# A change to a kernel

A Trainium2 kernel in raw Bass. Each change is traced through the code before it is run; then its result is given, and at the end why.

## The inputs

From the reference program:

~~~python
D_MODEL = 1024
BATCH = 1
SEQ = 512
DEPTH = 1
HEAD_DIM = 64
ROPE_THETA = 10000.0
RMS_EPS = 1e-6
NEG_INF = -1e30
Q_BLOCK = 64
A_HEADS = 8
IDX_HEADS = 8
IDX_DIM = 32
DSA_TOPK_MAX = 256
B_HEADS = 8
B_KV_HEADS = 2
B_GROUP = B_HEADS // B_KV_HEADS
CMP_LEN = 32
CMP_STRIDE = 16
CMP_HIDDEN = 128
SLC_LEN = 64
SLC_TOPN = 16
WINDOW = 512
N_GROUPS = 4
EXPERTS_PER_GROUP = 8
N_EXPERTS = N_GROUPS * EXPERTS_PER_GROUP
TOP_K_INNER = 2
D_EXPERT = 256
MOE_BLOCK = 256
IN_SPLITS = (A_HEADS * HEAD_DIM, HEAD_DIM, HEAD_DIM, IDX_HEADS * IDX_DIM, IDX_DIM, IDX_HEADS,
             B_HEADS * HEAD_DIM, 6 * B_KV_HEADS * HEAD_DIM, 3 * B_HEADS, D_MODEL, D_MODEL)
IN_WIDTH = sum(IN_SPLITS)
SPLIT_POINTS = tuple(int(v) for v in np.cumsum(IN_SPLITS)[:-1])
N_HEADS = 8
QK_NOPE_DIM = 128
QK_ROPE_DIM = 64
V_HEAD_DIM = 128
Q_LORA_RANK = 3 * D_MODEL // 8
KV_LORA_RANK = D_MODEL // 4
Q_BLOCK_2 = 128
CONV_CHANNELS = D_MODEL
CONV_WIDTH = 31
D_FF = 4 * D_MODEL
N_BRANCHES = 2
def setup_inputs(seed=0):
    out = dict(first_inputs(seed))
    for name, value in second_inputs(seed + 1).items():
        if name != "x":
            out[name + "_2"] = value
    for name, value in third_inputs(seed + 2).items():
        if name != "x":
            out[name + "_3"] = value
    return out
def setup_inputs(seed=0):
    import zlib
    import numpy as np
    out = dict(_drawn_inputs(seed))
    spreads = {}
    factors = {'b_group': 8.0, 'fox_bf_3': 4.84}
    for name, (base, spread) in spreads.items():
        noise = np.random.default_rng([zlib.crc32(name.encode()), seed]).standard_normal(out[name].shape)
        drawn = base * np.exp(spread * noise) if base else spread * noise
        out[name] = jnp.asarray(drawn.astype(out[name].dtype))
    for name, factor in factors.items():
        out[name] = (out[name] * factor).astype(out[name].dtype)
    return out
~~~

## The kernel

This version passes the check below. Parts that the changes do not touch are left out, as marked.

~~~python
from collections import deque
from contextlib import ExitStack
import numpy as np
import concourse.bass as bass
from concourse import mybir
ALU = mybir.AluOpType
ACT = mybir.ActivationFunctionType
F32 = mybir.dt.float32
F32R = mybir.dt.float32r
U32 = mybir.dt.uint32
I32 = mybir.dt.int32
AX = mybir.AxisListType.X
P = 128
L = 512
D = 1024
NT = 4
# ... lines 17 to 75 left out
        self.sem, self.n, self.at = sem, 0, {}
# ... lines 77 to 89 left out
        self.go, self.own, self.ends, self.name = engine, own, ends, name
        self.passed, self.last, self.tile = {}, None, 0
    def wait_ge(self, sem, val):
        if val and self.passed.get(sem, 0) < val:
            self.passed[sem] = val
            self.go.wait_ge(sem, val)
    def inc(self, signal, key=None, by=1):
        signal.n += by
        if key is not None:
            assert signal.at.get(key, signal.n) == signal.n, key
            signal.at[key] = signal.n
        self.last = (signal.sem, signal.n)
        return signal.sem, by
# ... lines 103 to 108 left out
        self.slot, self.pieces, self.before, self.freed, self.also = slot, pieces, before, None, []
class Norm:
    def __init__(self, tag, K, n, acc, ring, root, bank):
        self.tag, self.K, self.n, self.acc, self.ring, self.root, self.bank = tag, K, n, acc, ring, root, bank
    def square(self, k):
        return self.acc if k == 0 else self.ring[(k - 1) % len(self.ring)]
def build(nc, a, out):
    with ExitStack() as ctx:
# ... lines 117 to 124 left out
        KB = 1024
        RBASE = (nc.sbuf_base + 31) // 32 * 32
        sb("region", [P, 42 * KB + 8])
        def at(name, off, shape, dt=F32):
# ... lines 129 to 138 left out
        ps = [ctx.enter_context(nc.psum_tensor(f"ps{i}", [P, 512], F32)) for i in range(8)]
        tm = [sb(f"t{i}", [P, 512]) for i in range(8)]
# ... lines 141 to 144 left out
        eps, r2, eidi = col[:, 0:1], col[:, 4:8], col[:, 8:25].bitcast(I32)
# ... lines 146 to 160 left out
        mm, tp = signal("s_mm"), signal("s_tp")
        ev, hi, own_a = signal("s_ev"), signal("s_hi"), signal("s_act")
        dv, lo, own_v = signal("s_dv"), signal("s_lo"), signal("s_dve")
# ... lines 164 to 177 left out
        ident, ones = C("ident"), C("ones")
        sw64, sw32 = C("swap64"), C("swap32")
        def vcol(name, k):
            return vec[:, VCOL[name] + k:VCOL[name] + k + 1]
# ... lines 182 to 189 left out
        def columns(slot, w, cols, K=8):
# ... lines 191 to 201 left out
        def tile(s, v, K, ring=(0, 1, 2)):
# ... lines 203 to 206 left out
        def stream(slot, w, cols, K=8, ring=(0, 1, 2)):
# ... lines 208 to 213 left out
        def pair_of(t):
            K, n = tiles[t][2], tiles[t][1].shape[2]
            return [b[:, 0:K * n].rearrange("p (k n) -> p k n", k=K) for b in pair[tiles[t][3]]]
        def act_hi(e, upto):
            while e.tile <= min(upto, e.tile_end):
# ... lines 219 to 222 left out
                A_(e).activation(pair_of(t)[0], tiles[t][1], ACT.Copy).then_inc(*e.inc(hi, ("hi", t)))
                e.tile += 1
        def dve_lo(e, upto):
            while e.tile <= min(upto, e.tile_end):
# ... lines 227 to 229 left out
                e.go.tensor_tensor(p[1], tiles[t][1], p[0].bitcast(F32), ALU.subtract).then_inc(*e.inc(lo, ("lo", t)))
# ... lines 231 to 233 left out
        def pe_tile(e, t, bank, src, arrived=None):
            e.wait_ge(*lo(("lo", t)))
            p, K = pair_of(t), tiles[t][2]
            for k in range(K):
                high, low = (s[k] if isinstance(s, list) else s[:, k, :] for s in src[0:2])
                if arrived is not None:
                    e.wait_ge(*arrived(k))
                e.go.matmul(bank, p[0][:, k, :], high, start=k == 0, stop=False)
                e.go.matmul(bank, p[0][:, k, :], low, start=False, stop=False)
                i = e.go.matmul(bank, p[1][:, k, :], high, start=False, stop=k == K - 1)
            i.then_inc(*e.inc(mm, ("tile", t)))
# ... lines 245 to 255 left out
        def turns(e, items, key):
            for dst, src in items:
                k = src.shape[0]
                i = e.go.transpose(dst, src, ident[0:k, 0:k])
            i.then_inc(*e.inc(tp, key))
        def act_square(e, N, k, src):
            if k > len(N.ring):
                e.wait_ge(*dv((N.tag, "add", k - len(N.ring))))
            e.go.activation(N.square(k)[:], src, ACT.Square).then_inc(*e.inc(ev, (N.tag, "sq", k)))
        def dve_fold(e, N, k):
            e.wait_ge(*ev((N.tag, "sq", k)))
            if k > 1:
                e.wait_ge(*dv((N.tag, "add", k - 1)))
            e.go.tensor_tensor(N.acc[:], N.acc[:], N.square(k)[:], ALU.add).then_inc(*e.inc(dv, (N.tag, "add", k)))
        def pe_sum(e, N):
            e.wait_ge(*dv((N.tag, "add", N.K - 1)))
            products_at(e, [(N.bank[:, i:i + 1], N.acc[:, P * i:P * i + P], ones[:, 0:1]) for i in range(NT)], (N.tag, "sum"))
        def act_root(e, N):
            e.wait_ge(*mm((N.tag, "sum")))
            e.wait_ge(*dv("eps"))
            e.go.activation(N.root, N.bank[:, 0:NT], ACT.Sqrt, bias=eps, scale=1.0 / N.n).then_inc(*e.inc(ev, (N.tag, "root")))
        def dve_recip(e, N):
            e.wait_ge(*ev((N.tag, "root")))
            e.go.reciprocal(N.root, N.root).then_inc(*e.inc(dv, (N.tag, "recip")))
        def pe_spread(e, N):
            e.wait_ge(*dv((N.tag, "recip")))
            items = []
            for i in range(NT):
# ... lines 284 to 289 stand in the diff
        c1 = 6.28125
        c2 = float(int((TWO - c1) * 2 ** 21) / 2 ** 21)
        c3 = float(TWO - c1 - c2)
        def dve_angles(e, tag, w, pos, ang, kk):
            o = CCOL["invf"][0]
            e.go.tensor_scalar(ang, pos, con[:, o + w:o + w + 1], None, ALU.mult).then_inc(*e.inc(own_v))
            e.wait_ge(*e.last)
            for j, shift in ((0, 0.25), (1, 0.0)):
# ... lines 298 to 300 left out
                e.go.tensor_scalar(kk, kk, 12582912.0, 12582912.0, ALU.add, ALU.subtract).then_inc(*e.inc(own_v))
# ... lines 302 to 344 left out
        first = [(sA, wA, P * m, P, None, "rope", qa[:, m, :]) for m in range(4)]
        first += [(sB, wB, 0, P, None, "rope", ka)]
        first += [(sB, wB, 192 + P * m, P, None, "rope32", qi[:, m, :]) for m in range(2)]
        first += [(sB, wB, 128, 64, i, "copy", va[:, i, :]) for i in range(NT)]
# ... lines 349 to 374 left out
        def p1_act(e):
# ... lines 376 to 381 left out
            for g in range(NG):
# ... lines 383 to 393 left out
                if kind == "gates":
                    i = first[g][4]
                    e.go.activation(dst, b[:, 0:128], ACT.Copy).then_inc(*e.inc(own_a))
                    e.go.activation(gi[:, i, 24:32], b[:, 152:160], ACT.Copy).then_inc(*e.inc(own_a))
                    e.go.activation(gi[:, i, 0:24], b[:, 128:152], ACT.Sigmoid).then_inc(*e.inc(ev, ("p1", g)))
                elif g < 4 or kind == "both":
                    e.go.activation(dst, b[:, 0:n], ACT.Copy, scale=-0.125).then_inc(*e.inc(ev, ("p1", g)))
                else:
                    e.go.activation(dst, b[:, 0:n], ACT.Copy).then_inc(*e.inc(ev, ("p1", g)))
# ... lines 403 to 410 left out
        def p1_dve(e):
            e.go.memset(eps, 1e-6).then_inc(*e.inc(dv, "eps"))
# ... lines 413 to 490 left out
        def cmp_pe(e):
# ... lines 492 to 503 left out
            for which in range(2):
                e.wait_ge(*ev(("row", which)))
# ... lines 506 to 515 left out
        def cmp_act(e):
            for which in range(2):
                e.wait_ge(*mm(("row", which)))
                e.go.activation(pe_row[0:1, which, :], ps[3 * which][0:1, 0:128], ACT.Copy).then_inc(*e.inc(ev, ("row", which)))
            for which in range(2):
                e.wait_ge(*mm(("col", which)))
                e.go.activation(pe_b[:, which, 0:1], ps[3 * which + 2][:, 0:1], ACT.Copy).then_inc(*e.inc(own_a))
# ... lines 523 to 525 left out
            for which in range(2):
                for g in range(2):
                    e.wait_ge(*mm(("cmp", which, g)))
                    b = ps[6 + g] if which == 0 else ps[g]
                    if which == 0:
                        e.go.activation(kc[:, g, 0:31], b[:, 0:31], ACT.Copy).then_inc(*e.inc(ev, ("cmp", which, g)))
                    else:
                        e.go.activation(vc[0:31, g, :], b[0:31, 0:64], ACT.Copy).then_inc(*e.inc(ev, ("cmp", which, g)))
        class Turns:
# ... lines 535 to 552 left out
            def take(self, e, key, dst, src):
# ... lines 554 to 556 left out
                else:
                    e.go.activation(dst, src, ACT.Copy).then_inc(*e.inc(ev, ("take", key)))
# ... lines 559 to 721 left out
        def att1_act(e):
            e.tile_end = gate_t[15]
            e.wait_ge(*dv(("roped", len(turned_) - 1)))
            for t in range(LAST):
                if t < NU:
# ... lines 727 to 731 left out
                    if kind == "c":
                        e.go.activation(sv_of(t), sv_of(t), ACT.Exp, scale=-1.0).then_inc(*e.inc(ev, ("exp", t)))
# ... lines 734 to 738 left out
                if sc:
# ... lines 740 to 742 left out
                    e.wait_ge(*dv(("acc", k - 1)))
                    e.go.activation(tm[6][:, 0:n], turns1.bank(("sc", k))[:, 0:n], ACT.Relu).then_inc(*e.inc(ev, ("relu", k)))
                if t < 4:
                    for k in (2 * t, 2 * t + 1):
                        e.go.activation(hpE[0][:, k, :], h[:, k, :], ACT.Copy).then_inc(*e.inc(ev, ("hpE", k)))
# ... lines 748 to 750 left out
                if m is not None and s == 4:
# ... lines 752 to 755 left out
                    e.go.activation(gates1[m], ps[7][:], ACT.Copy).then_inc(*e.inc(ev, ("gate", m)))
                    if m + 2 < 16:
                        act_hi(e, gate_t[m + 2])
        def att1_dve(e):
            e.tile_end = gate_t[15]
            side = side0 = sel = None
            for t in range(LAST):
# ... lines 763 to 786 left out
                if t < NU and ni < NT:
                    n, acc = P * (ni + 1), work[ni % 2]
# ... lines 789 to 793 left out
                            e.go.tensor_scalar(acc[:, 0:n], tm[6][:, 0:n], wcol, None, ALU.mult).then_inc(*e.inc(dv, ("acc", k)))
# ... lines 795 to 807 left out
                if t < NU and t % PER == 0 and t // PER:
                    i = t // PER
                    n, acc = P * (i + 1), work[i % 2]
# ... lines 811 to 819 left out
                    e.go.tensor_reduce(S[:, 0:8], sv, AX, ALU.add).then_inc(*e.inc(dv, ("sum", 4 * i)))
# ... lines 821 to 869 left out
        def merge_pe(e, M, src, then=None):
# ... lines 871 to 876 left out
                pe_tile(e, M.wy[m], ps[3 + m % 3][:], M.parts, (lambda k: dv((M.tag, "low", k))) if m == 0 else None)
# ... lines 878 to 898 left out
        def merge_dve(e, M, then=None):
# ... lines 900 to 924 left out
        def split_act(e, pairs_, src, tag, arrived=None):
# ... lines 926 to 955 left out
        def mixE_act(e):
# ... lines 957 to 960 left out
            for w_ in range(2):
                for k in range(4):
                    e.wait_ge(*turns1.taken(("turn", NT - 1, w_ == 0)))
                    e.go.activation(brE[w_][0][k], brE[w_][2][:, k, :], ACT.Copy).then_inc(*e.inc(ev, ("brE", w_, k)))
# ... lines 965 to 967 left out
            def high(k):
                e.wait_ge(*dv(("mE", k)))
                e.wait_ge(*mm(("tile", gate_t[15])))
                e.go.activation(hpE[0][:, k, :], merged1[:, k, :], ACT.Copy).then_inc(*e.inc(ev, ("hpE2", k)))
# ... lines 972 to 987 left out
        def grown(e, k):
            e.go.activation(h[:, k, :], x[:, k, :], ACT.Copy, scale=vcol("norm_ffn", k)).then_inc(*e.inc(ev, ("h2", k)))
        def mixE_dve(e):
            e.tile_end = E_END - 1
            for w_ in range(2):
                e.wait_ge(*tp(("turn", NT - 1, w_ == 1)))
            def low(k):
                e.wait_ge(*ev(("hpE2", k)))
                e.go.tensor_tensor(hpE[1][:, k, :], merged1[:, k, :], hpE[0][:, k, :].bitcast(F32), ALU.subtract
                                   ).then_inc(*e.inc(dv, ("hpE2", k)))
# ... lines 998 to 1003 left out
            for m in range(8):
# ... lines 1005 to 1007 left out
                e.go.tensor_scalar(lw[:, m, :], lw[:, m, :], vcol("norm_ffn", m), None, ALU.mult).then_inc(*e.inc(dv, ("lw", m)))
# ... lines 1009 to 1027 left out
        def mixE_pe(e):
            for w_ in (False, True):
                e.wait_ge(*turns1.taken(("turn", NT - 1, w_)))
# ... lines 1031 to 1046 left out
        HALF, NMAIN, NB = 64, 16, 24
# ... lines 1048 to 1076 left out
        def route_sp(e):
# ... lines 1078 to 1082 left out
            e.go.dma_start(lb[:, 0:4], bass.AP(tensor=bg.tensor, offset=bg.offset, ap=[[0, P], [1, 4]])).then_inc(*e.inc(in_l, None, 16))
            e.go.dma_start(lb[:, 4:36], bass.AP(tensor=be.tensor, offset=be.offset, ap=[[0, P], [1, 32]])).then_inc(*e.inc(in_l, "l", 16))
# ... lines 1085 to 1089 left out
        def tokens_sp(e):
            e.wait_ge(*dv(("yE", 15)))
            src = a["tokens"]
            e.go.dma_start(tokens, bass.AP(tensor=src.tensor, offset=src.offset, ap=[[0, P], [1, 512]])).then_inc(*e.inc(in_tok, "tok", 16))
        def route_pe(e):
            def row(j):
# ... lines 1096 to 1098 left out
                if j >= 4:
                    e.wait_ge(*ev(("row", *rows_[j - 4])))
# ... lines 1101 to 1120 left out
        def route_act(e):
            e.wait_ge(*mm("logits"))
            e.go.activation(lgT[0:36, :], ps[6][0:36, :], ACT.Copy).then_inc(*e.inc(ev, "lgT"))
            e.wait_ge(*mm(("n2", "sum")))
            e.wait_ge(*dv("eps"))
            e.go.activation(r2, ps[7][:, 0:4], ACT.Sqrt, bias=eps, scale=1.0 / D).then_inc(*e.inc(ev, ("n2", "root")))
            grown(e, 7)
            e.wait_ge(*dv(("n2", "recip")))
            for i in range(NT):
                for c in range(2):
                    e.wait_ge(*tp(("row", i, c)))
                    e.go.activation(rowb[i][:, 512 * c:512 * c + 512], ps[row_nth[i, c] % 4][:], ACT.Copy, scale=r2[:, i:i + 1]
                                    ).then_inc(*e.inc(ev, ("row", i, c)))
                e.wait_ge(*e.last)
                e.go.dma_start(d_h[P * i:P * i + P, :], rowb[i]).then_inc(*e.inc(out_row[i], "row", 16))
            for k in range(2):
                e.wait_ge(*mm(("slots", k)))
                e.go.activation(slot_of[k][:], ps[6 + k][:], ACT.Copy).then_inc(*e.inc(ev, ("slots", k)))
# ... lines 1139 to 1142 left out
            for k in range(2):
                e.wait_ge(*mm(("wrow", k)))
                e.go.activation(weight_of[k][:], ps[4 + k][:], ACT.Copy).then_inc(*e.inc(ev, ("wrow", k)))
        def route_dve(e):
# ... lines 1147 to 1153 left out
            e.wait_ge(*ev(("n2", "root")))
# ... lines 1155 to 1201 left out
            g.tensor_reduce(posf[:, :, 0], ru, AX, ALU.add).then_inc(*e.inc(own_v))
# ... lines 1203 to 1345 left out
        def moe_act(e, b0, b1):
# ... lines 1347 to 1352 left out
            def high(bb):
                for c in range(2):
                    e.wait_ge(*mm(("dn", bb, c)))
                    e.wait_ge(*mm(("cb", bb - 1, 7)))
                    e.go.activation(yo_hi[:, 512 * c:512 * c + 512], ps[6 + c][:], ACT.Copy).then_inc(*e.inc(ev, ("y", bb, c)))
            turned_x(b0)
            for bb in range(b0, b1):
# ... lines 1360 to 1363 left out
                e.go.activation(tm[bb % 2][:, 256:512], ps[2][:, 0:256], ACT.Copy).then_inc(*e.inc(ev, ("g", bb)))
# ... lines 1365 to 1369 left out
        def moe_dve(e, b0, b1):
            def low(bb):
                for c in range(2):
                    e.wait_ge(*ev(("y", bb, c)))
                    h_ = slice(512 * c, 512 * c + 512)
                    e.go.tensor_tensor(yo_lo[:, h_], ps[6 + c][:], yo_hi[:, h_].bitcast(F32), ALU.subtract).then_inc(*e.inc(dv, ("y", bb, c)))
# ... lines 1376 to 1387 left out
            for bb in range(b0, b1):
# ... lines 1389 to 1401 left out
                low(bb)
# ... lines 1403 to 1410 left out
        def pos2_sp(e):
            e.wait_ge(*dv(("n2", "recip")))
            src = a["positions_2"]
            e.go.dma_start(posi2, bass.AP(tensor=src.tensor, offset=src.offset, ap=[[0, P], [1, 512]])
# ... lines 1415 to 1425 left out
            e.passed = seen
        n3 = Norm("n3", 8, D, tm[0], tm[1:3], roots[0], ps[6])
        n4 = Norm("n4", 8, D, tm[4], tm[1:3], roots[1], ps[7])
        def back_act(e):
            for k in range(8):
# ... lines 1431 to 1446 stand in the diff
                dve_fold(e, n3, k)
            dve_recip(e, n3)
            dve_row(e, n3)
# ... lines 1450 to 1458 stand in the diff
        room = Room(arena, ARENA)
        cv, oT = room(8, 512), room(8, 512)
        room.top += 4096
        hb2 = [[room(512) for _ in range(4)] for _ in range(2)]
# ... lines 1463 to 1467 left out
        hpN = (at("hpb_hi", 64 * KB, [P, 8, 512], F32R), at("hpb_lo", 112 * KB, [P, 8, 512], F32R))
        K0 = len(slabs)
        MOE_END = mm, ("dn", NB - 1, 1)
# ... lines 1471 to 1488 left out
        for s in range(K0, K1):
            if slabs[s].before is None:
# ... lines 1491 to 1502 left out
        def p2_pe(e):
            for d in range(8):
                e.wait_ge(*dv(("xm", NB - 1, d)))
            for g in range(5):
                pe_tile(e, qk_t[g], ps[g][:], hpN, (lambda k: dv(("hpN", k))) if g == 0 else None)
            pe_sum(e, n_q)
            pe_tile(e, qk_t[5], ps[5][0:64, :], hpN)
            pe_sum(e, n_kv)
            e.wait_ge(*ev(("p2", 0)))
            pe_tile(e, fill_t[0], ps[0][:], hpN)
            pe_spread(e, n_q)
            pe_spread(e, n_kv)
            e.wait_ge(*ev(("p2", 5)))
            products(e, ps[4][0:64, :], [(sw64[0:64, 0:64], tm[7][0:64, :])], "swkr")
            for j in range(1, P2_FILL):
                e.wait_ge(*ev(("p2", j)))
                pe_tile(e, fill_t[j], ps[j][:], hpN)
        def p2_act(e):
# ... lines 1521 to 1524 left out
            for g in range(6):
                e.wait_ge(*mm(("tile", qk_t[g])))
                if g < 5:
                    N, k = (n_q, g) if g < 3 else (n_kv, g - 3)
                    e.go.activation(qk_dst[g], ps[g][:], ACT.Copy).then_inc(*e.inc(own_a))
                    act_square(e, N, k, ps[g][:])
                    ev.at["p2", g] = ev.at[N.tag, "sq", k]
                else:
                    e.go.activation(qk_dst[g], ps[g][0:64, :], ACT.Copy).then_inc(*e.inc(ev, ("p2", g)))
# ... lines 1534 to 1539 left out
        def fill_act(e, j):
            if j % 2 == 0:
                e.wait_ge(*mm(("tile", fill_t[j])))
                e.wait_ge(*dv(("fill", j - 1)))
                e.go.activation(sig_of(j)[:], fill_bank(j)[:], ACT.Tanh, scale=0.5).then_inc(*e.inc(ev, ("fill", j)))
# ... lines 1545 to 1656 left out
        def head2_act(e, hh, part):
            qn, qr, kn, vv = hb2[hh % 2]
            last = 4 * (hh - 2) + 3
            for key, dst, src in ((("qn", qn, ps[6][:]), ("qr", tm[7][0:64, :], ps[7][0:64, :])) if part == 0 else
# ... lines 1661 to 1665 left out
                if part == 0:
                    e.go.activation(dst, src, ACT.Copy, scale=-SC2).then_inc(*e.inc(ev, (key, hh)))
                else:
                    e.go.activation(dst, src, ACT.Copy).then_inc(*e.inc(ev, (key, hh)))
# ... lines 1670 to 1722 left out
        def att2_act(e):
            head2_act(e, 0, 0)
            head2_act(e, 0, 1)
            for t in range(STEPS2):
# ... lines 1727 to 1737 left out
                if 0 <= t - 3 < NU2 and units2[t - 3][1] == 0:
                    hh = units2[t - 3][0]
                    e.wait_ge(*mm(("o2", t - 3)))
                    e.go.activation(oT[:, hh, :], ps[4][:], ACT.Copy).then_inc(*e.inc(ev, ("oT", hh)))
# ... lines 1742 to 1747 left out
        def att2_dve(e):
            head2_dve(e, 0)
            for t in range(STEPS2):
                if 0 <= t - 1 < NU2:
# ... lines 1752 to 1756 left out
                    e.go.tensor_scalar(dg[(t - 1) % 2], ident, m[:, 3:4], None, ALU.mult).then_inc(*e.inc(dv, ("dg2", t - 1)))
# ... lines 1758 to 1769 left out
        def ln_pe(e, m):
# ... lines 1771 to 1776 left out
            if m == 5:
                e.wait_ge(*ev(("vv", 7)))
                pe_sum(e, n_ln)
            if m == 6:
                pe_spread(e, n_ln)
        def ln_act(e, m):
            if m == 4:
                for k in range(8):
                    e.wait_ge(*dv(("cv0", k)))
                    act_square(e, n_ln, k, cv[:, k, :])
            if m == 5:
                act_root(e, n_ln)
            if m == 7:
                for k in range(8):
                    e.wait_ge(*dv(("cvn", k)))
                    e.go.activation(cv[:, k, :], cv[:, k, :], ACT.Silu, bias=vcol("conv_ln_b_2", k)).then_inc(*e.inc(ev, ("cvs", k)))
        def ln_dve(e, m):
            if m < 3:
                conv_dve(e, len(taps2) if m == 2 else 20)
            if m == 4:
# ... lines 1797 to 1800 left out
                for k in range(8):
                    e.go.tensor_tensor(cv[:, k, :], cv[:, k, :], tm[3][:], ALU.subtract).then_inc(*e.inc(dv, ("cv0", k)))
                    if k >= 2:
                        dve_fold(e, n_ln, k - 1)
                dve_fold(e, n_ln, 7)
            if m == 5:
                dve_recip(e, n_ln)
            if m == 6:
                dve_row(e, n_ln)
                scaled(e, n_ln, cv, cv, "conv_ln_g_2", "cvn")
        merged2 = at("merged2", 144 * KB, [P, 8, 512])
        mo = oT
# ... lines 1813 to 1818 left out
                        [(mm, ("tile", mN[0].wy[7]))], merged2, True, rot, "b_pw2_2"))
        oN = [t for c in range(2) for t in stream(next(rot), a["w_out_2"], [(512 * c, 512)])]
        for s in (N_FIRST, N_FIRST + 1):
            slabs[s].also += [(mm, ("qr", 7)), (lo, ("lo", fill_t[15]))]
        N_END = len(tiles)
        n6 = Norm("n6", 8, D, tm[3], tm[4:6], roots[1], ps[7])
        n7 = Norm("n7", 8, D, tm[0], tm[1:3], roots[0], ps[6])
        def mixN_act(e):
            e.tile_end = N_END - 1
            merge_act(e, mN[0], None, lambda m: ln_act(e, m))
            merge_act(e, mN[1])
            e.wait_ge(*mm(("tile", mN[1].tiles[7])))
            split_act(e, hpN, merged2, "hpN2", lambda k: dv(("mNb", "used", k)))
            for m in range(8):
                act_hi(e, oN[m] + 2)
                e.wait_ge(*mm(("tile", oN[m])))
                e.go.activation(mo[:, m, :], ps[m % 3][:], ACT.Copy).then_inc(*e.inc(ev, ("mo", m)))
                e.wait_ge(*e.last)
                act_square(e, n6, m, mo[:, m, :])
# ... lines 1838 to 1846 stand in the diff
                e.go.scalar_tensor_tensor(out=src[:, k, :], in0=src[:, k, :], scalar=vcol(gain, k), in1=N.bank[:], op0=ALU.mult,
# ... lines 1848 to 1858 stand in the diff
                e.go.tensor_tensor(hp[1][:, k, :], bufs[k % len(bufs)][:], hp[0][:, k, :].bitcast(F32), ALU.subtract
                                   ).then_inc(*e.inc(dv, (tag, k)))
            for k in range(8):
                e.wait_ge(*dv((tag, k - len(bufs))))
                e.go.scalar_tensor_tensor(out=bufs[k % len(bufs)][:], in0=x[:, k, :], scalar=vcol(gain, k), in1=N.bank[:], op0=ALU.mult,
                                          op1=ALU.mult).then_inc(*e.inc(dv, (tag, "u", k)))
                if k:
                    low(k - 1)
            low(7)
        def norm_split_act(e, hp, tag, bufs):
            for k in range(8):
                e.wait_ge(*dv((tag, "u", k)))
                e.go.activation(hp[0][:, k, :], bufs[k % len(bufs)][:], ACT.Copy).then_inc(*e.inc(ev, (tag, k)))
        def mixN_dve(e):
            e.tile_end = N_END - 1
            merge_dve(e, mN[0], lambda m: ln_dve(e, m))
            merge_dve(e, mN[1])
            split_dve(e, hpN, merged2, "hpN2")
            for m in range(8):
# ... lines 1878 to 1884 stand in the diff
                e.wait_ge(*turns2.taken(("t2", u)))
            e.wait_ge(*ev(("oT", 7)))
            e.wait_ge(*filled(15))
            merge_pe(e, mN[0], hpN, lambda m: ln_pe(e, m))
            for m in range(5, 8):
                e.wait_ge(*ev(("mNa", "sig", m)))
                e.wait_ge(*dv(("mNa", "prod", m)))
            merge_pe(e, mN[1], hpN)
            for m in range(8):
                if m < 3:
                    e.wait_ge(*ev(("mNb", "sig", 5 + m)))
                else:
                    e.wait_ge(*ev(("mo", m - 3)))
# ... lines 1898 to 1905 stand in the diff
        f1, f2 = {}, {}
        for c in range(9):
            if c < 8:
                f1[c] = stream(next(rot), a["w_ff1_2"], [(512 * c, 512)])
            if c:
                f2[c - 1] = stream(next(rot), a["w_ff2_2"][512 * c - 512:512 * c, :], [(0, 1024)], K=4)
        F_END = len(tiles)
# ... lines 1913 to 1918 stand in the diff
                if c < 8:
# ... lines 1920 to 1927 stand in the diff
                    for m in range(8):
                        j = 8 * (c - 1) + m
                        if j >= 3:
                            e.wait_ge(*dv(("yF", j - 3)))
# ... lines 1932 to 1945 stand in the diff
            for c in range(9):
                if c < 8:
# ... lines 1948 to 1956 stand in the diff
                if c:
                    for m in range(8):
                        act_hi(e, f2[c - 1][m] + 2)
                        if c == 8:
# ... lines 1961 to 1972 stand in the diff
                e.wait_ge(*ev(("hidF", j)))
                e.go.tensor_tensor(hidp[c % 2][1][:, m, :], tm[j % 3][:], hidp[c % 2][0][:, m, :].bitcast(F32), ALU.subtract
                                   ).then_inc(*e.inc(dv, ("hidF", j)))
            for c in range(9):
                if c < 8:
# ... lines 1978 to 1985 stand in the diff
                if c:
                    for m in range(8):
                        j = 8 * (c - 1) + m
                        dve_lo(e, f2[c - 1][m] + 2)
                        e.wait_ge(*mm(("tile", f2[c - 1][m])))
                        b = ps[3 + j % 3][:]
                        if c == 1:
                            i = e.go.tensor_copy(yF[:, m, :], b)
                        else:
                            e.wait_ge(*dv(("yF", j - 8)))
                            i = e.go.tensor_tensor(yF[:, m, :], yF[:, m, :], b, ALU.add)
                        i.then_inc(*e.inc(dv, ("yF", j)))
# ... lines 1998 to 2004 stand in the diff
        room = Room(at("arena3", 112 * KB, [P, 12288]), 12288)
        y3, Bc = room(8, 512), room(512)
        FOX = room.top
        hb3 = [merged3[:, 0:7, :], room(7, 512)]
# ... lines 2009 to 2040 left out
            e.wait_ge(*mm(("tile", f2[7][7])))
            e.go.dma_start(conv3, a["conv3T"]).then_inc(*e.inc(in_g3, None, 16))
            e.go.dma_start(gb3[0:4, 0:1], a["gate_b3"][0:4, :]).then_inc(*e.inc(in_g3, None, 16))
            e.go.dma_start(gb3[0:12, 1:2], a["gate_b3"][4:16, :]).then_inc(*e.inc(in_g3, "g3", 16))
# ... lines 2045 to 2051 stand in the diff
                    e.wait_ge(*dv(("hp3", k)))
                    e.go.matmul(ps[j][0:m, :], gate_hi[:, k, c0:c0 + m], hp3[0][:, k, :], start=k == 0, stop=False)
                    e.go.matmul(ps[j][0:m, :], gate_hi[:, k, c0:c0 + m], hp3[1][:, k, :], start=False, stop=False)
                    i = e.go.matmul(ps[j][0:m, :], gate_lo[:, k, c0:c0 + m], hp3[0][:, k, :], start=False, stop=k == 7)
                i.then_inc(*e.inc(mm, ("tile", tG) if j else "ig"))
        def gates_pe2(e):
            e.wait_ge(*ev("floor"))
            e.wait_ge(*dv("Am"))
            turns(e, [(ps[0][:, 8 * i + 4 * w_:8 * i + 4 * w_ + 4], src[0:4, P * i:P * i + P])
                      for i in range(NT) for w_, src in enumerate((Am, ig))], "cols")
        def gates_act(e):
            norm_split_act(e, hp3, "hp3", tm[4:7])
            e.tile_end = len(tiles) - 1
# ... lines 2065 to 2069 left out
            e.go.activation(e_[0:12, :], e_[0:12, :], ACT.Exp, scale=-1.0).then_inc(*e.inc(ev, "zexp"))
# ... lines 2071 to 2073 left out
            e.go.activation(ig[0:4, :], ig[0:4, :], ACT.Exp, scale=-1.0).then_inc(*e.inc(ev, "floor"))
        def gates_dve(e):
# ... lines 2076 to 2078 left out
            norm_split_dve(e, n9, "norm_g_3", hp3, "hp3", tm[4:7])
            e.tile_end = len(tiles) - 1
# ... lines 2081 to 2092 left out
            step(g.scalar_tensor_tensor(out=z[0:12, :], in0=z[0:12, :], scalar=0.0, in1=e_[0:12, :], op0=ALU.min, op1=ALU.subtract))
            step(g.memset(z0[0:12, :], 1.0))
            step(g.tensor_tensor_scan(Bc[0:12, :], z0[0:12, :], z[0:12, :], 0.0, ALU.mult, ALU.add))
            step(g.tensor_tensor(aM[0:4, :], ig[0:4, :], Bc[0:4, :], ALU.subtract))
# ... lines 2097 to 2104 left out
        def spread(rows, n, r):
            idc = ident[0:n, r:r + 1]
            return [(bass.AP(tensor=idc.tensor, offset=idc.offset, ap=[idc.ap[0], [0, P]]), rows[0:n, :])]
# ... lines 2108 to 2146 left out
        def ml_pe(e):
            for t in range(-1, NM):
# ... lines 2149 to 2161 left out
                if 0 <= t - 3 < 16:
# ... lines 2163 to 2167 left out
                    e.wait_ge(*ev(("M", "sq", t - 5)))
# ... lines 2169 to 2206 left out
        def ml_act(e):
            def exp(t):
                if 0 <= t < 16:
# ... lines 2210 to 2212 left out
                    e.go.activation(w[:, 0:n], w[:, 0:n], ACT.Exp, bias=cols3[:, i, hh:hh + 1], scale=-1.0).then_inc(*e.inc(ev, ("M", "e", t)))
# ... lines 2214 to 2217 left out
            for t in range(-1, NM):
                if 0 <= t - 2 < 16:
                    ml_take(e, ("M", "t", t - 2), False)
                if 0 <= t - 3 < 16:
# ... lines 2222 to 2224 left out
                    e.go.activation(b, oM(t - 3), ACT.Square, accum_out=m[:, 4:5]).then_inc(*e.inc(ev, ("M", "sq", t - 3)))
                if 0 <= t - 4 < 16:
                    m = sm[(t - 4) % 12]
                    e.wait_ge(*dv(("M", "ms", t - 4)))
                    e.go.activation(m[:, 6:7], m[:, 5:6], ACT.Sqrt).then_inc(*e.inc(ev, ("M", "rt", t - 4)))
                if 0 <= t - 6 < 16:
                    ml_take(e, ("M", "ot", t - 6), False)
                for q, hh in plan_m[t]:
# ... lines 2233 to 2236 left out
                    if q == "row":
                        e.wait_ge(*mm(("M", "row", hh)))
                        e.wait_ge(*dv(("M", "wt", 4 * hh - 5)))
                        e.go.activation(hb3[hh % 2][:, 6, :], b[:], ACT.Copy).then_inc(*e.inc(ev, ("M", "ev", q, hh)))
# ... lines 2241 to 2243 left out
                    if q < 4:
                        e.wait_ge(*dv("pad3"))
                        e.wait_ge(*dv(("M", "cv", hh, q - 2) if q >= 2 else ("M", "cv", hh - 1, q + 2)))
                        e.go.activation(raws[q % 2][:, 3:515], b[:], ACT.Copy).then_inc(*e.inc(ev, ("M", "ev", q, hh)))
                    else:
                        e.wait_ge(*tp(("M", "v0", hh) if q == 5 else ("M", "v1", hh - 1)))
                        e.go.activation(tm[7][:], b[:], ACT.Copy).then_inc(*e.inc(ev, ("M", "ev", q, hh)))
# ... lines 2251 to 2253 left out
        def ml_dve(e):
            def wt(t):
                if 0 <= t < 16:
                    hh, i = unit3[t]
                    n = P * (i + 1)
                    if i == 3:
                        e.wait_ge(*ev(("M", "ev", "row", hh)))
                    e.wait_ge(*tp(("M", "t", t - 3)))
                    e.go.tensor_tensor(tm[t % 3][:, 0:n], hb3[hh % 2][:, 6, 0:n], cm(i), ALU.add).then_inc(*e.inc(dv, ("M", "wt", t)))
            for t in range(-1, NM):
# ... lines 2264 to 2285 left out
                if 0 <= t - 4 < 16:
                    m = sm[(t - 4) % 12]
                    e.wait_ge(*ev(("M", "sq", t - 4)))
# ... lines 2289 to 2316 left out
        def gz_pe(e):
            for key in SM.keys[-2:]:
                e.wait_ge(*turnsM.taken(key))
            e.wait_ge(*ev(("M", "sq", 15)))
# ... lines 2321 to 2420 left out
        def fox_act(e):
            for t in range(-1, NF):
                if 0 <= t < 32:
# ... lines 2424 to 2426 left out
                    e.go.activation(w[:, 0:n], w[:, 0:n], ACT.Exp, bias=m[:, 0:1], scale=-1.0, accum_out=m[:, 2:3]).then_inc(*e.inc(ev, ("F", "e", t)))
                if 0 <= t - 2 < 32:
                    fox_take(e, ("F", "t", t - 2), False)
                for q, hh in plan_f[t]:
# ... lines 2431 to 2434 left out
                    if q == "row":
                        e.wait_ge(*mm(("F", "row", hh)))
                        e.wait_ge(*dv(("F", "wt", 4 * hh - 5)))
                        e.go.activation(buf[:, 3, :], b[:], ACT.Copy).then_inc(*e.inc(ev, ("F", "ev", q, hh)))
# ... lines 2439 to 2453 left out
        def fox_dve(e):
            def wt(t):
                if 0 <= t < 32:
                    hh, i = unit3[t]
                    n = P * (i + 1)
                    if i == 3:
                        e.wait_ge(*ev(("F", "ev", "row", hh)))
# ... lines 2461 to 2766 left out
~~~

## The check

Each version is built for the chip and then run in the instruction-level simulator with its race detector on. The run must end, and the outputs must be finite and agree with the reference within bounds. A version can fail by a data race, a semaphore race, a deadlock, NaN or inf, wrong values, a read of memory that it has not written, or a refusal by the build. The simulator fills memory that was never written with NaN and refuses most reads of bytes that still belong to an earlier tile. The race detector takes semaphore waits and drains, with what follows from them, as order. Queue order serves between TensorE's matmuls and transposes, except in the row-tile case below; on another engine it does not order a compute instruction's write after an earlier compute instruction's read, whatever the distance. It also counts as data races, when nothing orders them, two engines on one PSUM bank and 32-partition quadrant, reads included; two matmuls from different row tiles of one tiling mode into one bank and quadrant; and two Pool instructions in which different Q7 cores both read or both write the same 16 partitions, the cores being counted from each operand's start partition. A wait on an engine's compute instruction covers its earlier compute instructions. Most reads of SBUF or PSUM bytes last written under another tensor's name are refused, padding included.

## Change 1, to the kernel above

~~~diff
--- before.py
+++ after.py
@@ -284,6 +284,22 @@
                 c = N.root[:, i:i + 1]
                 items.append((N.bank[:, P * i:P * i + P], bass.AP(tensor=c.tensor, offset=c.offset, ap=[c.ap[0], [0, P]]), ident))
             products_at(e, items, (N.tag, "row"))
+        def pe_gram(e, N, k, src):
+            for i in range(NT):
+                s = src[:, P * i:P * i + P]
+                m = e.go.matmul(N.bank[:, P * i:P * i + P], s, s, start=k == 0 and i == 0, stop=k == N.K - 1)
+            m.then_inc(*e.inc(mm, (N.tag, "gram", k)))
+        def dve_diagonal(e, N):
+            def four(v):
+                return v.rearrange("p (i n) -> p i n", i=NT)
+            e.wait_ge(*mm((N.tag, "gram", N.K - 1)))
+            every = bass.AP(tensor=ident.tensor, offset=ident.offset, ap=[ident.ap[0], [0, NT], *ident.ap[1:]])
+            e.go.tensor_tensor(four(N.acc[:]), four(N.bank[:]), every, ALU.mult).then_inc(*e.inc(own_v))
+            e.wait_ge(*e.last)
+            e.go.tensor_reduce(N.root, four(N.acc[:]), AX, ALU.add).then_inc(*e.inc(dv, (N.tag, "sum")))
+        def act_root_of(e, N):
+            e.wait_ge(*dv((N.tag, "sum")))
+            e.go.activation(N.root, N.root, ACT.Sqrt, bias=eps, scale=1.0 / N.n).then_inc(*e.inc(ev, (N.tag, "root")))
         def dve_row(e, N):
             e.wait_ge(*mm((N.tag, "row")))
         TWO = 2 * np.pi
@@ -1431,16 +1447,16 @@
                 e.wait_ge(*dv(("xm", NB - 1, k)))
                 act_square(e, n3, k, x[:, k, :])
             act_root(e, n3)
-            for k in range(8):
-                e.wait_ge(*dv(("x3", k)))
-                act_square(e, n4, k, x[:, k, :])
-            act_root(e, n4)
+            act_root_of(e, n4)
         def back_pe(e):
             for c in range(2):
                 e.wait_ge(*ev(("x", NB - 1, c)))
+                e.wait_ge(*dv(("y", NB - 1, c)))
             pe_sum(e, n3)
             pe_spread(e, n3)
-            pe_sum(e, n4)
+            for k in range(8):
+                e.wait_ge(*dv(("x3", k)))
+                pe_gram(e, n4, k, x[:, k, :])
             pe_spread(e, n4)
         def back_dve(e):
             for k in range(1, 8):
@@ -1450,9 +1466,7 @@
             for k in range(8):
                 e.go.scalar_tensor_tensor(out=x[:, k, :], in0=x[:, k, :], scalar=vcol("norm_final", k), in1=n3.bank[:],
                                           op0=ALU.mult, op1=ALU.mult).then_inc(*e.inc(dv, ("x3", k)))
-                if k >= 2:
-                    dve_fold(e, n4, k - 1)
-            dve_fold(e, n4, 7)
+            dve_diagonal(e, n4)
             dve_recip(e, n4)
             dve_row(e, n4)
         w2 = a["w_in_2"]
@@ -1838,9 +1852,9 @@
             act_root(e, n6)
             for m in range(8):
                 e.wait_ge(*dv(("x6", m)))
-                act_square(e, n7, m, x[:, m, :])
-            act_root(e, n7)
-        def add_norm(e, N, src, gain, tag, N2):
+                e.go.activation(hpN[0][:, m, :], x[:, m, :], ACT.Copy, scale=vcol("norm_mlp_pre_2", m)).then_inc(*e.inc(ev, ("hpF", m)))
+            act_root_of(e, n7)
+        def add_norm(e, N, src, gain, tag, then=None):
             dve_recip(e, N)
             dve_row(e, N)
             for k in range(8):
@@ -1848,11 +1862,10 @@
                                           op1=ALU.mult).then_inc(*e.inc(own_v))
                 e.wait_ge(*e.last)
                 e.go.tensor_tensor(x[:, k, :], x[:, k, :], src[:, k, :], ALU.add).then_inc(*e.inc(dv, (tag, k)))
-                if k >= 2:
-                    dve_fold(e, N2, k - 1)
-            dve_fold(e, N2, 7)
-            dve_recip(e, N2)
-            dve_row(e, N2)
+                if k and then is not None:
+                    then(k - 1)
+            if then is not None:
+                then(7)
         def norm_split_dve(e, N, gain, hp, tag, bufs):
             def low(k):
                 e.wait_ge(*ev((tag, k)))
@@ -1878,7 +1891,13 @@
                 dve_lo(e, oN[m] + 2)
                 if m >= 1:
                     dve_fold(e, n6, m)
-            add_norm(e, n6, mo, "norm_mix_post_2", "x6", n7)
+            def low(k):
+                e.wait_ge(*ev(("hpF", k)))
+                e.go.scalar_tensor_tensor(out=hpN[1][:, k, :], in0=x[:, k, :], scalar=vcol("norm_mlp_pre_2", k),
+                                          in1=hpN[0][:, k, :].bitcast(F32), op0=ALU.mult, op1=ALU.subtract).then_inc(*e.inc(dv, ("hpF", k)))
+            add_norm(e, n6, mo, "norm_mix_post_2", "x6", low)
+            dve_diagonal(e, n7)
+            dve_recip(e, n7)
         def mixN_pe(e):
             for u in (NU2 - 2, NU2 - 1):
                 e.wait_ge(*ev(("e2", u)))
@@ -1898,8 +1917,6 @@
                 pe_tile(e, oN[m], ps[m % 3][:], hpN, (lambda k: dv(("hpN2", k))) if m == 0 else None)
             pe_sum(e, n6)
             pe_spread(e, n6)
-            pe_sum(e, n7)
-            pe_spread(e, n7)
         yF = cv
         hidp = [(at(f"hid{j}h", (96 + 32 * j) * KB, [P, 4, 512], F32R), at(f"hid{j}l", (104 + 32 * j) * KB, [P, 4, 512], F32R))
                 for j in range(2)]
@@ -1913,6 +1930,10 @@
         n8 = Norm("n8", 8, D, tm[3], tm[4:6], roots[1], ps[7])
         n9 = Norm("n9", 8, D, tm[0], tm[1:3], roots[0], ps[6])
         def ffn_pe(e):
+            def first_k(k):
+                e.wait_ge(*dv(("x6", k)))
+                pe_gram(e, n7, k, x[:, k, :])
+                return dv(("hpF", k))
             for m in range(5, 8):
                 e.wait_ge(*ev(("mo", m)))
             for c in range(9):
@@ -1920,8 +1941,10 @@
                     for m in range(4):
                         j = 4 * c + m
                         if j >= 3:
-                            e.wait_ge(*ev(("relu2", j - 3)))
-                        pe_tile(e, f1[c][m], ps[j % 3][:], hpN, (lambda k: dv(("hpF", k))) if j == 0 else None)
+                            e.wait_ge(*dv(("relu2", j - 3)))
+                        pe_tile(e, f1[c][m], ps[j % 3][:], hpN, first_k if j == 0 else None)
+                        if j == 1:
+                            pe_spread(e, n7)
                 if c:
                     for k in range(4):
                         e.wait_ge(*dv(("hidF", 4 * c - 4 + k)))
@@ -1932,14 +1955,15 @@
                         pe_tile(e, f2[c - 1][m], ps[3 + j % 3][:], hidp[(c - 1) % 2])
             pe_sum(e, n8)
             pe_spread(e, n8)
-            pe_sum(e, n9)
+            for k in range(8):
+                e.wait_ge(*dv(("x8", k)))
+                pe_gram(e, n9, k, x[:, k, :])
             pe_spread(e, n9)
         def ffn_act(e):
-            norm_split_act(e, hpN, "hpF", tm[4:7])
             e.tile_end = F_END - 1
             def high(j):
                 c, m = j // 4, j % 4
-                e.wait_ge(*dv(("sq", j)))
+                e.wait_ge(*ev(("sq", j)))
                 if c >= 2 and m == 0:
                     e.wait_ge(*mm(("tile", f2[c - 2][7])))
                 e.go.activation(hidp[c % 2][0][:, m, :], tm[j % 3][:], ACT.Copy).then_inc(*e.inc(ev, ("hidF", j)))
@@ -1948,9 +1972,8 @@
                     for m in range(4):
                         j = 4 * c + m
                         act_hi(e, f1[c][m] + 2)
-                        e.wait_ge(*mm(("tile", f1[c][m])))
-                        e.wait_ge(*dv(("hidF", j - 3)))
-                        e.go.activation(tm[j % 3][:], ps[j % 3][:], ACT.Relu).then_inc(*e.inc(ev, ("relu2", j)))
+                        e.wait_ge(*dv(("relu2", j)))
+                        e.go.activation(tm[j % 3][:], tm[j % 3][:], ACT.Square).then_inc(*e.inc(ev, ("sq", j)))
                         if m:
                             high(j - 1)
                     high(4 * c + 3)
@@ -1961,12 +1984,8 @@
                             e.wait_ge(*dv(("yF", 56 + m)))
                             act_square(e, n8, m, yF[:, m, :])
             act_root(e, n8)
-            for m in range(8):
-                e.wait_ge(*dv(("x8", m)))
-                act_square(e, n9, m, x[:, m, :])
-            act_root(e, n9)
+            act_root_of(e, n9)
         def ffn_dve(e):
-            norm_split_dve(e, n7, "norm_mlp_pre_2", hpN, "hpF", tm[4:7])
             e.tile_end = F_END - 1
             def low(j):
                 c, m = j // 4, j % 4
@@ -1978,8 +1997,12 @@
                     for m in range(4):
                         j = 4 * c + m
                         dve_lo(e, f1[c][m] + 2)
-                        e.wait_ge(*ev(("relu2", j)))
-                        e.go.tensor_tensor(tm[j % 3][:], tm[j % 3][:], tm[j % 3][:], ALU.mult).then_inc(*e.inc(dv, ("sq", j)))
+                        e.wait_ge(*mm(("tile", f1[c][m])))
+                        e.wait_ge(*dv(("hidF", j - 3)))
+                        if j == 0:
+                            dve_row(e, n7)
+                        e.go.scalar_tensor_tensor(out=tm[j % 3][:], in0=ps[j % 3][:], scalar=0.0, in1=n7.bank[:], op0=ALU.max, op1=ALU.mult
+                                                  ).then_inc(*e.inc(dv, ("relu2", j)))
                         if m:
                             low(j - 1)
                     low(4 * c + 3)
@@ -1998,7 +2021,10 @@
                         if c == 8 and m >= 2:
                             dve_fold(e, n8, m - 1)
             dve_fold(e, n8, 7)
-            add_norm(e, n8, yF, "norm_mlp_post_2", "x8", n9)
+            add_norm(e, n8, yF, "norm_mlp_post_2", "x8")
+            dve_diagonal(e, n9)
+            dve_recip(e, n9)
+            dve_row(e, n9)
         w3 = a["w_in_3"]
         hp3 = pair_at("hpc", 64)
         merged3 = at("merged3", 96 * KB, [P, 8, 512])
@@ -2045,7 +2071,7 @@
         def gates_pe(e):
             for m in range(61, 64):
                 e.wait_ge(*dv(("yF", m)))
-            e.wait_ge(*ev(("relu2", 31)))
+            e.wait_ge(*dv(("relu2", 31)))
             e.wait_ge(*lo(("lo", tG)))
             for j, (c0, m) in enumerate(((0, 4), (4, 12))):
                 for k in range(8):
~~~

### Trace

1. The hunks in order.
 - New helpers. `pe_gram` writes `N.bank` in four 128-column matmuls per k and increments `mm`. `dve_diagonal` reads the bank, writes `N.acc` and `N.root`, and increments `dv` "sum". `act_root_of` takes Sqrt in place on `N.root`.
 - `back_*`: n4 (tm[4], roots[1], ps[7]) moves to the gram form, and PE gains a wait on `dv(("y", NB-1, c))`.
 - `mixN_act`: writes `hpN[0]` = x·gain. `add_norm` takes a `then` callback.
 - `mixN_dve`: `low` writes `hpN[1]`, then comes `dve_diagonal(e, n7)` and recip. `mixN_pe` loses the sum and spread of n7.
 - `ffn_pe`: the n7 gram runs inside the first `pe_tile`, and the spread follows tile j=1. The n9 gram comes at the end.
 - `ffn_act` and `ffn_dve`: the relu with row scale moves to DVE, the square moves to ACT, and both `norm_split` calls go.
 - `gates_pe` waits on `dv` for relu2.

2. Gram numerics. For block i, `s.T @ s` is 128×128 over 128 channels, and its diagonal is the sum of squares per token. `start=k == 0 and i == 0` clears the bits of the whole 2 KiB bank over four quadrants. Blocks i=1..3 at k=0 find clear bits and overwrite, and k=1..7 add. This is the idiom the Trainium skill's PSUM page gives for groups that share a bank on disjoint columns. In fp32, 4×128 columns fill exactly 512.

3. Diagonal. `every` has shape [128, 4, 128] with step 0 on i. The product goes to `N.acc`, and the reduce over X gives [128, 4], which is the layout `pe_spread` reads as `N.root[:, i:i + 1]`. The multiply has one PSUM input and one SBUF input. `e.wait_ge(*e.last)` orders the reduce behind it.

4. Back section. Does PE write ps[7] while DVE still reads it for `low`? The new `e.wait_ge(*dv(("y", NB - 1, c)))` closes that. The gram for k waits on `dv(("x3", k))`. DVE issues all eight x3 before `dve_diagonal`, and PE's earlier steps need only n3. The chain is x3 → gram 7 → diagonal → "sum" → ACT root → recip → spread → row, with no cycle. ACT's in-place Sqrt is ordered by `dv((N.tag, "sum"))`, and the reciprocal by `ev` root.

5. Overwriting hpN. ACT writes `hpN[0]` for hpF after its loop over `mm(("tile", oN[m]))` has reached m=7, so the PE reads of merged2's split are finished. DVE's `low(k)` waits on `ev(("hpF", k))`, which carries the same order. At k=1, `low(0)` waits on ACT, and ACT needs only x6 0, already issued. k=7 is followed by `then(7)`. Once x6 is made, `hpN` is complete without further help from PE.

6. Now the n7 gram. In `mixN_dve`, after `add_norm`, comes `dve_diagonal(e, n7)`, whose first wait is `mm((N.tag, "gram", 7))`. Who issues that gram? Only `first_k`, passed as `arrived` in `pe_tile(e, f1[c][m], ps[j % 3][:], hpN, first_k if j == 0 else None)`.

7. `pe_tile` begins with `e.wait_ge(*lo(("lo", t)))`, and `arrived(k)` is called only later, inside the k loop. The PE queue therefore holds the wait for lo of tile f1[0][0] ahead of every n7 gram matmul. Has DVE issued that lo before the diagonal?

8. `N_END = len(tiles)` is taken right after oN is streamed, and `f1[0]` is streamed after that. So f1[0][0] has an index of at least N_END. `mixN_dve` sets `e.tile_end = N_END - 1`, and `dve_lo` runs `while e.tile <= min(upto, e.tile_end)`. At m=7, `dve_lo(e, oN[7] + 2)` asks past the end and is cut at N_END−1. The lo of f1[0][0] is not made in this section.

9. The first call that can make it is `dve_lo(e, f1[c][m] + 2)` in `ffn_dve`, after `e.tile_end = F_END - 1`. That stands behind `dve_diagonal(e, n7)` and `dve_recip(e, n7)` in the DVE stream. The cycle:
 - DVE waits for n7 gram 7.
 - PE, before gram 0, waits for lo of f1[0][0].
 - That lo comes later on DVE.

 Before the change, PE did `pe_sum(e, n7)` in `mixN_pe`, with no f1 tile in front, so there was no such cycle.

10. Does ACT offer a way out? `mixN_act` also has `e.tile_end = N_END - 1`, and it ends in `act_root_of(e, n7)`, which waits on `dv` "sum" behind the stuck diagonal. The hi half of f1[0][0] is made only in `ffn_act`, so it is stuck too. Could `passed` drop the wait? It drops only values already waited for on the same semaphore, and the lo count of a new tile is higher. The cycle holds on every schedule.

11. Remaining places. The FFN algebra is sound: max(W·(x·gain), 0)·r with r>0 equals relu of the normed product, and it is squared afterwards. The new `scalar_tensor_tensor(... in0=ps[j % 3][:], ..., in1=n7.bank[:] ...)` takes two PSUM tensors, since n7's bank is ps[6]. By the Trainium skill's PSUM page, VectorE may take only one; the second reads as zeros and no error is reported. That is a second fault, later in the run. The printed lines do not show whether the build refuses it.

12. The n9 part: the gram waits on x8, which `add_norm` issues entirely before `dve_diagonal(e, n9)`, with no tile wait between. It has no cycle. In `high`, `ev(("sq", j))` orders ACT's own read. The hidF j−3 wait, moved to DVE, covers reuse of tm[j % 3], because dv hidF itself follows ev hidF.

13. Weighing. The cycle of steps 6 to 10 is certain and is met before any relu2 instruction runs. The two-PSUM operand would come first only if the builder rejects it. The forecast is a deadlock between DVE, PE and ACT at the end of the mixN section.

Verdict before the run: it deadlocks (chance of passing: 4 in 100).

### Result

The version was refused by the build.

~~~text
AssertionError: scalar_tensor_tensor: in0 and in1 cannot both be in PSUM; an instruction reads at most one non-scalar input from PSUM (copy one to SBUF first)
  line 2750, in build: @block.vector
  line 2752, in _: dve_program(Lane(e, own_v, ends, "dve"))
  line 2717, in dve_program: ffn_dve(e)
  line 2004, in ffn_dve: e.go.scalar_tensor_tensor(out=tm[j % 3][:], in0=ps[j % 3][:], scalar=0.0, in1=n7.bank[:], op0=ALU.max, op1=ALU.mult
~~~

## Trying a fix

Step 11 found this fault: in0 `ps[j % 3][:]` and in1 `n7.bank[:]`, which is ps[6], are both PSUM at line 2004. The row needs an SBUF copy, and tm[6] is free there. For the cycle of steps 6 to 10, the grams are put ahead of `pe_tile`.

~~~diff
--- before.py
+++ after.py
@@ -1918,4 +1918,7 @@
             pe_sum(e, n6)
             pe_spread(e, n6)
+            for k in range(8):
+                e.wait_ge(*dv(("x6", k)))
+                pe_gram(e, n7, k, x[:, k, :])
         yF = cv
         hidp = [(at(f"hid{j}h", (96 + 32 * j) * KB, [P, 4, 512], F32R), at(f"hid{j}l", (104 + 32 * j) * KB, [P, 4, 512], F32R))
@@ -1931,8 +1934,4 @@
         n9 = Norm("n9", 8, D, tm[0], tm[1:3], roots[0], ps[6])
         def ffn_pe(e):
-            def first_k(k):
-                e.wait_ge(*dv(("x6", k)))
-                pe_gram(e, n7, k, x[:, k, :])
-                return dv(("hpF", k))
             for m in range(5, 8):
                 e.wait_ge(*ev(("mo", m)))
@@ -1943,5 +1942,5 @@
                         if j >= 3:
                             e.wait_ge(*dv(("relu2", j - 3)))
-                        pe_tile(e, f1[c][m], ps[j % 3][:], hpN, first_k if j == 0 else None)
+                        pe_tile(e, f1[c][m], ps[j % 3][:], hpN, (lambda k: dv(("hpF", k))) if j == 0 else None)
                         if j == 1:
                             pe_spread(e, n7)
@@ -2002,5 +2001,7 @@
                         if j == 0:
                             dve_row(e, n7)
-                        e.go.scalar_tensor_tensor(out=tm[j % 3][:], in0=ps[j % 3][:], scalar=0.0, in1=n7.bank[:], op0=ALU.max, op1=ALU.mult
+                            e.go.tensor_copy(tm[6][:], n7.bank[:]).then_inc(*e.inc(own_v))
+                            e.wait_ge(*e.last)
+                        e.go.scalar_tensor_tensor(out=tm[j % 3][:], in0=ps[j % 3][:], scalar=0.0, in1=tm[6][:], op0=ALU.max, op1=ALU.mult
                                                   ).then_inc(*e.inc(dv, ("relu2", j)))
                         if m:
~~~

Only in0 now comes from PSUM, and the copy is waited for before its first use. The n7 grams wait only for x6, so the diagonal, root and reciprocal can finish before any f1 tile is split. The old norm split also wrote tm[6] at this point, and n8 takes only tm[3:6]. The risk lies in left-out lines and in orders that the moved relu and square rely on, which the first refusal kept from being run. Chance of passing: 80 in 100.

The patched version stopped with an error in the simulator.

~~~text
RuntimeError: I-4713: start=False matmul into ps7 outside an open accumulation group in that PSUM bank (none started, already stopped, or the data belongs to another group): missing start=True?
~~~

### A second try, on top of the first

The run shows that the first fault is gone: the build passed, and a fault in `pe_gram` that the refusal hid now shows. Of the printed grams only n4's goes to ps7. Matmul 0 of k=0 opens the one group for four column blocks, but `stop=k == N.K - 1` sets stop on each block. At k=7 block 0 therefore closes it, and blocks 1 to 3 come with start=False after a stop. The message, which lists several reasons, would equally fit a refusal of block 1 at k=0, and its number does not tell which. The change's flags are at fault either way. One repair is one whole group per block. Restarting every block at k=0 in the old order would clear its neighbours' bits, so i becomes the outer loop: each block runs k=0..7, and a later start finds finished sums. All three gram sites need it.

~~~diff
--- before.py
+++ after.py
@@ -285,9 +285,11 @@
                 items.append((N.bank[:, P * i:P * i + P], bass.AP(tensor=c.tensor, offset=c.offset, ap=[c.ap[0], [0, P]]), ident))
             products_at(e, items, (N.tag, "row"))
-        def pe_gram(e, N, k, src):
+        def pe_gram(e, N, src, tag):
             for i in range(NT):
-                s = src[:, P * i:P * i + P]
-                m = e.go.matmul(N.bank[:, P * i:P * i + P], s, s, start=k == 0 and i == 0, stop=k == N.K - 1)
-            m.then_inc(*e.inc(mm, (N.tag, "gram", k)))
+                for k in range(N.K):
+                    e.wait_ge(*dv((tag, k)))
+                    s = src[:, k, P * i:P * i + P]
+                    m = e.go.matmul(N.bank[:, P * i:P * i + P], s, s, start=k == 0, stop=k == N.K - 1)
+            m.then_inc(*e.inc(mm, (N.tag, "gram", N.K - 1)))
         def dve_diagonal(e, N):
             def four(v):
@@ -1455,7 +1457,5 @@
             pe_sum(e, n3)
             pe_spread(e, n3)
-            for k in range(8):
-                e.wait_ge(*dv(("x3", k)))
-                pe_gram(e, n4, k, x[:, k, :])
+            pe_gram(e, n4, x, "x3")
             pe_spread(e, n4)
         def back_dve(e):
@@ -1918,7 +1918,5 @@
             pe_sum(e, n6)
             pe_spread(e, n6)
-            for k in range(8):
-                e.wait_ge(*dv(("x6", k)))
-                pe_gram(e, n7, k, x[:, k, :])
+            pe_gram(e, n7, x, "x6")
         yF = cv
         hidp = [(at(f"hid{j}h", (96 + 32 * j) * KB, [P, 4, 512], F32R), at(f"hid{j}l", (104 + 32 * j) * KB, [P, 4, 512], F32R))
@@ -1955,7 +1953,5 @@
             pe_sum(e, n8)
             pe_spread(e, n8)
-            for k in range(8):
-                e.wait_ge(*dv(("x8", k)))
-                pe_gram(e, n9, k, x[:, k, :])
+            pe_gram(e, n9, x, "x8")
             pe_spread(e, n9)
         def ffn_act(e):
~~~

Each column block now has its own start and stop, and no group is open when the next start clears the bank's bits, so both readings of the message are met. Only the increment of gram 7 was waited for, and it still follows all 32 matmuls. All x3, x6 and x8 products are issued before their diagonals, so no cycle arises. What the stop hid remains: a race in the moved relu or square, or a bound on the values. Chance of passing: 82 in 100.

The patched version passed the check.

The run confirms both repairs together, in the simulator only; the patched version was not run on a chip. It cures the operand fault. Moving the n7 grams and reordering the blocks were not tested alone, so it is not shown that a repair needs one whole group per block. Given up: the grams inside the first f1 tile, and work on blocks 1 to 3 before the last k arrives. That `tm[6]` is free rested partly on left-out lines.

## Why change 1 failed

The Trainium skill's PSUM page lets a VectorE instruction take at most one tensor input from PSUM, and the builder asserts it as the instruction is emitted. Before the change, `norm_split_dve` multiplied `x`, which is in SBUF, by the row in the bank, and ACT's Relu read the tile's bank alone, so no instruction had two.

The second fault falls under a rule that the simulator applies to matmuls issued as they are in this kernel: one with start=False has to fall inside a group that is open in its bank, and a stop closes that group. With one start for four interleaved blocks, a stop on each block breaks this at k=7. On trn2 that page gives the stop flag no observable effect; what counts there is that a start clears the bits of the whole bank. By that page the old order, with its single start and disjoint columns, would form the same sums on trn2, so the reordering only satisfies the simulator's rule. Before the change the sums came from `pe_sum`, which did not interleave chains over k in one bank.

On a chip. The build refuses this version, so no program exists and nothing reaches a chip.

The trace in hindsight. Step 11 found the real line, both PSUM operands and the rule, then left the build's answer open, and step 13 ranked by run order. That ranking was the error. An assertion on operands is raised while the instruction is emitted, before any queue can stall. Both `ps` and the `Norm` for n7 are printed, and a refusal by the build is among the listed ways to fail, so that refusal should have been ranked ahead of the deadlock.

The cycle of steps 6 to 10 follows from the printed code, but no run reached it. The patched version does not have it, because the n7 grams stand in `mixN_pe`, with no f1 tile in front.

Step 2 checked only `start`; it passed over `stop=k == N.K - 1` on all four blocks. The first try left those flags in place too, and its run stopped in a gram on ps7. The runs do not tell whether the stop alone was objected to, or already the missing start of blocks 1 to 3.

To carry over. When a change moves a multiply onto a matmul result, trace every tensor input of the new VectorE instruction to SBUF or PSUM, and rank a second PSUM input ahead of any deadlock, because this builder asserts on it while emitting. Where several column blocks share a bank, check the stop of each matmul as well as its start, because this simulator follows both.
